# A change to a kernel

A Trainium2 kernel in Tile. Each change is traced through the code before it is run; then its result is given, and at the end why.

## The inputs

From the reference program:

~~~python
D_MODEL = 1024
BATCH = 1
SEQ = 2048
DEPTH = 1
DEC_BATCH = 1
DEC_SEQ = 32
PAST_LEN = 2048
CHUNK = 64
Q_BLOCK = 128
MIX_W = D_MODEL
LRU_W = MIX_W // 2
LRU_HEADS = 8
LRU_BLK = LRU_W // LRU_HEADS
CONV_W = 4
LRU_C = 8.0
MLA_HEADS = 8
QK_NOPE = 64
QK_ROPE = 32
V_DIM = 64
Q_LORA = D_MODEL // 4
KV_LORA = D_MODEL // 8
MLA_W = MLA_HEADS * V_DIM
IN_COLS = 2 * LRU_W + Q_LORA + KV_LORA + QK_ROPE
D_FF = 4 * D_MODEL
ROPE_BASE = 10000.0
EPS = 1e-6
ATTN_SCALE = (QK_NOPE + QK_ROPE) ** -0.5
NEG_INF = -1e30
kernel_name = "hymba_rglru_mla_streaming_step"
_drawn_inputs = setup_inputs
def setup_inputs(seed: int = 0) -> dict:
    key = jax.random.key(seed)
    ks = jax.random.split(key, 32)
    f32 = jnp.float32
    def nrm(k, shape, scale):
        return jax.random.normal(k, shape, f32) * scale
    def gain(k, n):
        return 1.0 + 0.05 * jax.random.normal(k, (DEPTH, n), f32)
    a0 = jax.random.uniform(ks[31], (DEPTH, LRU_W), f32, 0.9, 0.999)
    return {
        "x_prompt": nrm(ks[0], (BATCH, SEQ, D_MODEL), 1.0),
        "x_sample": nrm(ks[1], (DEC_BATCH, DEC_SEQ, D_MODEL), 1.0),
        "cache_ckv": nrm(ks[2], (DEPTH, DEC_BATCH, PAST_LEN, KV_LORA), 1.0),
        "cache_krope": nrm(ks[3], (DEPTH, DEC_BATCH, PAST_LEN, QK_ROPE), 0.5),
        "state_lru_h": nrm(ks[4], (DEPTH, DEC_BATCH, LRU_W), 0.5),
        "state_conv": nrm(ks[5], (DEPTH, DEC_BATCH, CONV_W - 1, LRU_W), 0.5),
        "norm_pre_mix": gain(ks[6], D_MODEL),
        "norm_post_mix": gain(ks[7], D_MODEL),
        "norm_pre_mlp": gain(ks[8], D_MODEL),
        "norm_post_mlp": gain(ks[9], D_MODEL),
        "w_in": nrm(ks[10], (DEPTH, D_MODEL, IN_COLS), D_MODEL ** -0.5),
        "conv_w": nrm(ks[11], (DEPTH, CONV_W, LRU_W), 0.5),
        "conv_b": nrm(ks[12], (DEPTH, LRU_W), 0.02),
        "lru_w_a": nrm(ks[13], (DEPTH, LRU_HEADS, LRU_BLK, LRU_BLK), LRU_BLK ** -0.5),
        "lru_b_a": nrm(ks[14], (DEPTH, LRU_W), 0.02),
        "lru_w_i": nrm(ks[15], (DEPTH, LRU_HEADS, LRU_BLK, LRU_BLK), LRU_BLK ** -0.5),
        "lru_b_i": nrm(ks[16], (DEPTH, LRU_W), 0.02),
        "lru_lambda": jnp.log(a0) - jnp.log1p(-a0),
        "q_norm": gain(ks[17], Q_LORA),
        "w_uq": nrm(ks[18], (DEPTH, Q_LORA, MLA_HEADS, QK_NOPE + QK_ROPE), Q_LORA ** -0.5),
        "kv_norm": gain(ks[19], KV_LORA),
        "w_ukv": nrm(ks[20], (DEPTH, KV_LORA, MLA_HEADS, QK_NOPE + V_DIM), KV_LORA ** -0.5),
        "w_out": nrm(ks[21], (DEPTH, MIX_W, D_MODEL), MIX_W ** -0.5),
        "w_up": nrm(ks[22], (DEPTH, D_MODEL, D_FF), D_MODEL ** -0.5),
        "w_down": nrm(ks[23], (DEPTH, D_FF, D_MODEL), D_FF ** -0.5),
    }
def setup_inputs(seed=0):
    import zlib
    import numpy as np
    out = dict(_drawn_inputs(seed))
    spreads = {}
    factors = {'cache_krope': 2.836, 'lru_b_a': 8.0, 'lru_b_i': 6.486, 'q_norm': 5.787}
    for name, (base, spread) in spreads.items():
        noise = np.random.default_rng([zlib.crc32(name.encode()), seed]).standard_normal(out[name].shape)
        drawn = base * np.exp(spread * noise) if base else spread * noise
        out[name] = __import__('jax').numpy.asarray(drawn.astype(out[name].dtype))
    for name, factor in factors.items():
        out[name] = (out[name] * factor).astype(out[name].dtype)
    return out
~~~

## The kernel

This version passes the check below. Parts that the changes do not touch are left out, as marked.

~~~python
from contextlib import ExitStack
import numpy as np
import concourse.bass as bass
import concourse.tile as tile
from concourse import mybir
F32 = mybir.dt.float32
F32R = mybir.dt.float32r
BF16 = mybir.dt.bfloat16
AF = mybir.ActivationFunctionType
ALU = mybir.AluOpType
AX = mybir.AxisListType
PSUM = bass.MemoryType.PSUM
DRAM = bass.MemoryType.DRAM
D = 1024
KD = 8
LRU = 512
G = 4
# ... lines 18 to 25 left out
EPS = 1e-6
SCALE = float((NOPE + NR) ** -0.5)
NEG = -1e30
TB = 256
def rope_consts(n_prompt, past):
# ... lines 31 to 34 left out
    rows = np.concatenate([c, c, -s, s], axis=1).astype(np.float32)
    return np.ascontiguousarray(rows)
def host_layout(**inp):
    f = {k: np.asarray(v) for k, v in inp.items()}
    xp, xs = f["x_prompt"][0], f["x_sample"][0]
# ... lines 40 to 91 left out
    rows = rope_consts(n, past)
# ... lines 93 to 95 left out
class Step:
# ... lines 97 to 111 left out
    def __init__(self, nc, tc, A, O, n_prompt, past):
        self.nc, self.tc, self.A, self.O = nc, tc, A, O
        self.n, self.past = n_prompt, past
        self.nt = n_prompt // 128
        self.nb = n_prompt // TB
        self.ntok = n_prompt + S
        b0 = 1024 if n_prompt >= 2048 else 256
        self.blocks = [(0, b0), (b0, self.ntok)]
        self.TM = max(b - a for a, b in self.blocks)
    def pool(self, ctx, name, bufs, space=None, side=None):
        kw = {} if space is None else {"space": space}
        if space is not DRAM:
            kw["reuse_waits"] = "tile"
        if side is not None:
            kw["side"] = side
        return ctx.enter_context(self.tc.tile_pool(name=name, bufs=bufs, **kw))
    def split(self, hi, lo, src, he, le):
        nc = self.nc
        if he is nc.scalar:
            r = nc.scalar.activation(out=hi, in_=src, func=AF.Copy)
        elif he is nc.gpsimd:
            r = nc.gpsimd.tensor_scalar(out=hi, in0=src, scalar1=1.0, scalar2=0.0, op0=ALU.mult, op1=ALU.add)
        else:
            r = nc.vector.tensor_copy(out=hi, in_=src)
        le.tensor_sub(lo, src, hi.bitcast(F32))
        return r
# ... lines 138 to 142 left out
    def rsqrt_mean(self, out, ss, n):
        nc = self.nc
        nc.vector.tensor_scalar(out=out, in0=ss, scalar1=1.0 / n, scalar2=EPS, op0=ALU.mult, op1=ALU.add)
        p = out.shape[0]
        nc.gpsimd.tensor_tensor(out=out, in0=out, in1=self.neg_half[:p], op=ALU.pow)
    def consts(self, ctx):
# ... lines 149 to 166 left out
        self.neg_half = p.tile([128, 1], F32, name="neg_half")
# ... lines 168 to 173 left out
        self.ident = p.tile([128, 128], F32, name="ident")
# ... lines 175 to 185 left out
        self.x1_d = self.dram.tile([self.ntok, D], F32, name="x1_d")
    def front(self, ca, cb):
        nc, A, O = self.nc, self.A, self.O
        C = NQ + NKV + NR
        xpad = TB + S + 4
        with ExitStack() as ctx:
            cwa = ExitStack()
            wp = self.pool(cwa, "wa", 1, side="right")
            tp = self.pool(ctx, "lru_t", 1)
# ... lines 195 to 205 left out
            pt = self.pool(ctx, "pt", 1, PSUM)
# ... lines 207 to 227 left out
            def load_x(b, parts=2, also=None):
                n = size(b)
                xt = xr1.tile([128, KD, TB + S], F32, name="xt_raw_t", tag="xr")
                xp = (xa, xb)[(self.nb - b) % 2]
# ... lines 232 to 234 left out
                st = KD // parts
# ... lines 236 to 246 left out
            def stats(b):
                n = size(b)
                rps = pr.tile([128, 512], F32, name="rps", tag="rps")
                for t in range((n + 127) // 128):
                    m = min(128, n - t * 128)
                    i = 2 * b + t
                    xr = rp.tile([128, D], F32, name="xrow_t", tag="xr")
                    src = A["x_rows"][i * 128 : i * 128 + 128] if m == 128 else A["xs_rows"]
                    nc.sync.dma_start(out=xr[:m], in_=src)
                    ss = t2.tile([128, 1], F32, name="ss", tag="ss")
# ... lines 257 to 297 left out
            def latents(i, o, xh, xlo, sp_t):
# ... lines 299 to 310 left out
                ss = t2.tile([128, 2], F32, name="ss2", tag="ss2")
                rs = t2.tile([128, 2], F32, name="rs2", tag="rs2")
# ... lines 313 to 344 left out
            def lat_t(i, m, o, qn, kv, k4, sp_t):
                last = i >= self.nt - TB // 128
# ... lines 347 to 433 left out
            late = []
            xl_prev = None
            nxt = None
            for b in range(self.nb):
                end = b == self.nb - 1
# ... lines 439 to 441 left out
                if b == 0:
                    piece = load_wa(0)
                    xh, xlo = load_x(0, 4, piece)
                    load_wa(1)
                    r_all = None
                else:
                    xh, xlo = nxt
                    r_all = r_next
                xl = t2.tile([128, G, 3 + xpad], F32, name="xl", tag="xl")
# ... lines 451 to 458 left out
                held = []
                def evac(m, ps):
                    nonlocal xc, gt
                    if m < 4:
                        nc.vector.tensor_mul(xl[:, m, 3 : 3 + TB], ps[:, :TB], r_all[:, :TB])
                        if end:
                            nc.vector.tensor_mul(xl[:, m, TB + 6 : TB + 6 + S], ps[:, TB:n], r_all[:, TB:n])
                        g = m
                        if g == 0:
                            xc = tp.tile([128, G, xpad], F32, name="xc", tag="xc")
                        nc.gpsimd.tensor_scalar(
                            out=xc[:, g, :w], in0=xl[:, g, 0:w], scalar1=self.conv_w(0, g),
                            scalar2=self.conv_b[:, g : g + 1], op0=ALU.mult, op1=ALU.add,
                        )
                        for k in range(1, 4):
                            nc.vector.scalar_tensor_tensor(
                                out=xc[:, g, :w], in0=xl[:, g, k : k + w], scalar=self.conv_w(k, g),
                                in1=xc[:, g, :w], op0=ALU.mult, op1=ALU.add,
                            )
                    else:
                        if m == 4:
                            gt = tp.tile([128, G, xpad], F32, name="gt", tag="gt")
                        nc.vector.tensor_mul(gt[:, m - 4, :n], ps[:, :n], r_all[:, :n])
                        if m == 7:
                            nc.scalar.activation(out=gt[:, :, :n], in_=gt[:, :, :n], func=AF.Gelu_apprx_tanh)
                            if not end:
                                warm = t2.tile([128, 1], F32, name="warm", tag="warm")
                                nc.scalar.activation(out=warm, in_=gt[:, 0, :1], func=AF.Sigmoid)
# ... lines 487 to 495 left out
                    ps = pp.tile([128, 512], F32, name="ps", tag="ps")
# ... lines 497 to 515 left out
                else:
                    cwa.close()
                    pieces = [(rp, "xr", D)] + [(xa, x, KD * TB) for x in ("hi", "lo")] + [(xr1, "xr", KD * (TB + S))]
                    free = []
                    def stage(w):
                        while not any(f.shape[1] >= w for f in free):
                            pool, tag, size_ = pieces.pop(0)
                            free.append(pool.tile([128, size_], F32, name="lraw", tag=tag))
# ... lines 524 to 593 left out
    def early(self, ca, stage, raw_q):
# ... lines 595 to 598 left out
        todo = []
# ... lines 600 to 613 left out
        ps = pool.tile([128, 512], F32, name="psk", tag=tag)
# ... lines 615 to 663 left out
        for h, raw in enumerate(stage):
# ... lines 665 to 668 left out
    def attn(self):
        nc, A, O = self.nc, self.A, self.O
        with ExitStack() as ctx:
            vp = self.pool(ctx, "v", 1)
            ptp = self.pool(ctx, "pt", self.NPT)
            st = self.pool(ctx, "st", 4)
# ... lines 675 to 735 left out
            def score_items(h, j):
                s = h % 3
                rows = [[], []]
                items = []
                def row(t):
                    i = 2 * j + t
                    nparts = -(-(i + 1) // 4)
                    cuts, k0 = [], 0
                    for x in range(nparts):
                        k1 = k0 + 128 * ((i + 1 + nparts - 1 - x) // nparts)
                        cuts.append((k0, k1))
                        k0 = k1
                    S_ = {}
                    def part(c, k0, k1):
                        def go():
# ... lines 751 to 759 left out
                            last = c == nparts - 1
# ... lines 761 to 774 left out
                            nc.scalar.activation(
                                out=p[:, :ln], in_=ps[:, :ln], func=AF.Exp, bias=nm[:, c1], scale=1.0,
                                accum_out=ls[:, c1],
# ... lines 778 to 782 left out
                    def finish(nm, ls):
                        r = st.tile([128, 1], F32, name="r", tag="r")
                        e = None
                        if nparts == 1:
                            nc.vector.reciprocal(out=r, in_=ls[:, :1])
                        else:
                            m = st.tile([128, 1], F32, name="m", tag="m")
                            e = st.tile([128, 4], F32, name="e", tag="e")
                            w = st.tile([128, 4], F32, name="w", tag="w")
                            c = slice(0, nparts)
                            nc.vector.tensor_reduce(out=m, in_=nm[:, c], axis=AX.X, op=ALU.min)
                            nc.scalar.activation(out=e[:, c], in_=nm[:, c], func=AF.Exp, bias=m, scale=-1.0)
                            nc.vector.tensor_mul(w[:, c], e[:, c], ls[:, c])
                            nc.vector.reduce_sum(r, w[:, c], axis=AX.X)
                            nc.vector.reciprocal(out=r, in_=r)
                        for x, (p, k0, k1) in enumerate(rows[t]):
                            self.seen = nc.gpsimd.tensor_scalar(
                                out=p[:, : k1 - k0], in0=p[:, : k1 - k0], scalar1=r,
                                scalar2=0.0 if e is None else e[:, x : x + 1],
                                op0=ALU.mult, op1=ALU.add if e is None else ALU.mult,
                            )
                    for c, (k0, k1) in enumerate(cuts):
                        items.append((3 * max(k1 - k0, 256) / 2.4, part(c, k0, k1)))
                row(0)
                row(1)
                return items, rows
            def weighted_steps(h, j, rows):
                def blk(t, kk):
                    for p, k0, k1 in rows[t]:
                        if k0 <= 128 * kk < k1:
                            return p[:, 128 * kk - k0 : 128 * kk - k0 + 128]
                S_ = {}
                def step(u):
                    def tr():
                        pt = ps_t.tile([128, 512], F32, name="ptp", tag="ptp")
                        if u < j:
                            order = [(2 * u, 0), (2 * u, 1), (2 * u + 1, 0), (2 * u + 1, 1)]
                            c0 = 0
                        else:
                            order = [None, (2 * u + 1, 1), (2 * u, 0), (2 * u, 1)]
# ... lines 823 to 828 left out
                        for x, o in enumerate(order):
                            if o is not None:
                                nc.tensor.transpose(
                                    out=pt[:, 128 * x : 128 * x + 128], in_=blk(o[1], o[0]), identity=self.ident
                                )
                        nc.scalar.activation(out=hi[:, c0:], in_=pt[:, c0:], func=AF.Copy)
                        nc.vector.tensor_sub(lo[:, c0:], pt[:, c0:], hi[:, c0:].bitcast(F32))
                        S_[u] = hi, lo
                    def pv():
# ... lines 838 to 840 left out
                        hi, lo = S_.pop(u)
                        kks = (2 * u, 2 * u + 1) if u < j else (2 * u + 1, 2 * u)
                        for y, part in enumerate((hi, lo)):
                            for x, kk in enumerate(kks):
# ... lines 845 to 849 left out
                        if u == j:
                            os_ = op.tile([64, 256], F32, name="os", tag="os")
                            ot = op.tile([64, 256], F32, name="ot", tag="ot")
                            nc.scalar.activation(out=ot, in_=po[64:], func=AF.Copy)
# ... lines 854 to 862 left out
            def rope_keys(s, b):
                c = slice(512 * b, 512 * b + 512)
                with self.tc.issue_after(self.seen.ins):
                    for x in (self.k_hi, self.k_lo):
                        nc.gpsimd.tensor_scalar(
                            out=x[s][64:, c], in0=x[0][64:, c].bitcast(F32), scalar1=1.0, scalar2=0.0,
                            op0=ALU.mult, op1=ALU.add,
                        )
            NJ = self.nt // 2
            qcur = {}
            qseen = set()
            def put_q(h, b, tags=None):
                qseen.add((h, b))
# ... lines 876 to 880 left out
            for u in range(NJ):
                v_after.setdefault([j for j in orders[3] if j >= u][-1], []).append(u)
            sc, steps = [], []
            for gi, (h, j) in enumerate(groups):
                it, rows = score_items(h, j)
                sc.append(it)
                steps.append((h, j, rows))
            wins = list(dict.fromkeys((h, j // 2) for h, j in groups))
            def stage_wo(k):
                if k % 2 == 0:
                    x = "hi" if k % 4 == 0 else "lo"
                    t = self.mlb.tile([128, max(self.n, 2048)], F32, name="wo_raw", tag=f"k_{x}2")
                    stage[k], stage[k + 1] = t[:, :D], t[:, D : 2 * D]
                self.load_wo(k, [stage[k]])
            stage = {}
            def extra(gi):
# ... lines 897 to 899 left out
                if h == HEADS - 1 and pos == 0:
                    own = [w for w in wins if w[0] == h]
                    for w, tags in zip(own[1:], (None, ("uk_hi", "uk_lo"), ("uv_hi", "uv_lo"))):
                        out.append((1300, lambda w=w, tags=tags: put_q(*w, tags)))
                elif gi + 1 < len(groups) and h < HEADS - 1:
                    w = wins.index((h, j // 2))
                    if self.QE == 0:
                        h2, j2 = groups[gi + 1]
                        if wins.index((h2, j2 // 2)) > w and wins[w + 1] not in self.first_q:
                            out.append((1300, lambda: put_q(*wins[w + 1])))
                    elif gi == 0 or w > wins.index((groups[gi - 1][0], groups[gi - 1][1] // 2)):
                        if wins[w + 1] not in qcur and wins[w + 1][0] < HEADS - 1 or wins[w + 1] == wins[-self.nt // 4]:
                            out.append((self.QC, lambda: put_q(*wins[w + 1])))
                for q in range(2):
                    if h == HEADS - 2 and pos == min(2 + q, NJ - 1):
                        tags = (("uk_hi", "uk_lo"), ("uv_hi", "uv_lo"))[q % 2]
                        out.append((0, lambda q=q, tags=tags: self.load_wo(4 + q, [
                            wp.tile([128, 512], F32, name="wo_raw", tag=t) for t in tags
                        ])))
                for q, k in enumerate((6, 7, 0, 1, 2, 3)):
                    if h == HEADS - 1 and pos == min(1 + q, NJ - 1):
                        out.append((0, lambda k=k: stage_wo(k)))
                if pos == 0 and h + 1 < HEADS:
                    out.append((0, lambda: load_wq(h + 1)))
                if pos == min(2, NJ - 1):
                    out.append((700, lambda: gen_q_sample(h)))
                if h < 2:
                    for b in range(nkb):
                        if pos == min(max(2, 2 * b + 1), NJ - 1):
                            out.append((0, lambda b=b: rope_keys(h + 1, b)))
                if h == 0:
                    for b in range(max(1, self.kdone), nkb):
                        if j == 2 * b - 1:
                            out.append((650, lambda b=b: gen_k(0, b)))
                if h % 2 == 1 and h + 1 < HEADS and j in kslots:
                    for b in kslots[j]:
                        out.append((650, lambda b=b: gen_k((h + 1) // 2, b)))
# ... lines 937 to 939 left out
            for b in range(nkb):
                kslots.setdefault(min(NJ - 1, 1 + b * NJ // (nkb + 1)), []).append(b)
# ... lines 942 to 946 left out
            events = [(-1e9, n, x[1]) for n, x in enumerate(sc[0])]
            t0 = 0
            tr, pv = [], []
            for gi, (h, j, rows) in enumerate(steps):
                its = (extra(gi + 1) + sc[gi + 1]) if gi + 1 < len(groups) else []
                span = STEP * (j + 1) + sum(c for c, _ in its)
                acc = 0
                tot = sum(c for c, _ in its) or 1
                for c, e in its:
                    events.append((t0 + span * acc / tot - self.LEAD, len(events), e))
                    acc += c
                if h == 0:
                    for i in (2 * j, 2 * j + 1):
                        events.append((t0 - self.VL, len(events), lambda i=i: gen_v(0, i)))
                for u, (f, g) in enumerate(weighted_steps(h, j, rows)):
                    tr.append(f)
                    pv.append(g)
                    p = len(pv) - 1
                    events.append((t0 + span * u / (j + 1), len(events), p))
                t0 += span
            events.sort(key=lambda e: e[:2])
# ... lines 968 to 970 left out
            for _, _, e in events:
# ... lines 972 to 974 left out
                while n_tr < min(len(pv), e + 1 + self.AHEAD):
# ... lines 976 to 979 left out
    def sample_steps(self, ctx):
# ... lines 981 to 984 left out
        kp = self.pool(ctx, "sk", 1)
        t2 = self.pool(ctx, "st2", 2)
        ps_o = self.pool(ctx, "ps_o", 1, PSUM)
        ps_t = self.pool(ctx, "ps_t", 1, PSUM)
# ... lines 989 to 1005 left out
        def load():
            nc.sync.dma_start(out=ukt, in_=A["w_ukt"])
            nc.sync.dma_start(out=uv, in_=A["w_uv"])
            for b in range(0, past, 512):
                c = slice(b, min(past, b + 512))
# ... lines 1011 to 1013 left out
                nc.scalar.activation(out=kr[64:, c], in_=raw[64:, :w], func=AF.Copy)
                nc.vector.tensor_sub(kr[:64, c], raw[64:, :w], kr[64:, c].bitcast(F32))
            for b in range(0, past, 512):
                c = slice(b, min(past, b + 512))
# ... lines 1018 to 1022 left out
                self.split(kv_hi[:, i0:i1], kv_lo[:, i0:i1], raw[:, : i1 - i0], nc.scalar, nc.vector)
            self.split(ktn[0], ktn[1], self.lat_s[:, 0], nc.gpsimd, nc.vector)
            new = slice(past, nk)
            nc.scalar.activation(out=kr[64:, new], in_=self.lat_s[64:, 1], func=AF.Copy)
            nc.vector.tensor_sub(kr[:64, new], self.lat_s[64:, 1], kr[64:, new].bitcast(F32))
            self.split(kvn[0][:S], kvn[1][:S], self.kvs_rows, nc.gpsimd, nc.vector)
            q = self.qs[64:].rearrange("p h s -> p (h s)")
            nc.scalar.activation(out=qb[64:], in_=q, func=AF.Copy)
            nc.vector.tensor_sub(qa[64:], q, qb[64:].bitcast(F32))
            nc.scalar.activation(out=qa[:64], in_=q, func=AF.Copy)
        def queries():
# ... lines 1034 to 1038 left out
            nc.scalar.activation(out=ql[0], in_=pq, func=AF.Copy)
            nc.vector.tensor_sub(ql[1], pq, ql[0].bitcast(F32))
        def scores(m, c):
            k0, k1 = cuts[c]
            mc = slice(128 * m, 128 * m + 128)
            ps = ps_t.tile([128, 512], F32, name="pss", tag="pt")
            k2 = min(k1, past)
            for a, b, hi, lo in ((k0, k2, kt_hi[:, k0:k2], kt_lo[:, k0:k2]), (past, k1, ktn[0], ktn[1])):
                if a < b:
                    o = ps[:, a - k0 : b - k0]
# ... lines 1049 to 1051 left out
            src = ps[:, : k1 - k0]
            nc.vector.tensor_reduce(out=nm[m][:, c : c + 1], in_=src, axis=AX.X, op=ALU.max, negate=True)
            nc.scalar.activation(
                out=p_all[m][:, k0:k1], in_=src, func=AF.Exp, bias=nm[m][:, c : c + 1], scale=1.0,
                accum_out=ls[m][:, c : c + 1],
            )
            if c == npart - 1:
# ... lines 1059 to 1062 left out
                nc.scalar.activation(out=e, in_=nm[m], func=AF.Exp, bias=mn, scale=-1.0)
# ... lines 1064 to 1066 left out
                nc.vector.tensor_scalar(out=w, in0=e, scalar1=mn, scalar2=None, op0=ALU.mult)
                for x, (a, b) in enumerate(cuts):
                    nc.gpsimd.tensor_scalar(
                        out=p_all[m][:, a:b], in0=p_all[m][:, a:b], scalar1=w[:, x : x + 1], scalar2=0.0,
                        op0=ALU.mult, op1=ALU.add,
                    )
        parts = {}
        def turn(u):
            kks = [k for k in (u, u + 1) if k <= nkt]
            pt = ps_t.tile([128, 2, 2, 128], F32, name="ptp", tag="pt")
            hi = t2.tile([128, 2, 256], F32R, name="pt_hi", tag="pt_hi")
            lo = t2.tile([128, 2, 256], F32R, name="pt_lo", tag="pt_lo")
            for x, kk in enumerate(kks):
                kw = min(128, nk - 128 * kk)
                for m in range(2):
                    nc.tensor.transpose(
                        out=pt[:kw, x, m], in_=p_all[m][:, 128 * kk : 128 * kk + kw], identity=self.ident
                    )
            kw = min(128, nk - 128 * kks[0])
            src = pt[:kw, : len(kks)].rearrange("p a b c -> p a (b c)")
            nc.scalar.activation(out=hi[:kw, : len(kks)], in_=src, func=AF.Copy)
            nc.vector.tensor_sub(lo[:kw, : len(kks)], src, hi[:kw, : len(kks)].bitcast(F32))
            parts[u] = kks, kw, hi, lo
        def weigh(u):
# ... lines 1091 to 1093 left out
            kks, kw, hi, lo = parts.pop(u)
            for x, kk in enumerate(kks):
                vh, vl = (kv_hi[:, kk], kv_lo[:, kk]) if kk < nkt else (kvn[0][:kw], kvn[1][:kw])
                self.mm3(po, vh, vl, hi[:kw, x], lo[:kw, x], kk == 0, kk == nkt)
            if kks[-1] == nkt:
                nc.scalar.activation(out=ol, in_=po, func=AF.Copy)
        def values():
# ... lines 1101 to 1107 left out
            nc.scalar.activation(out=ov, in_=pv, func=AF.Copy)
            nc.sync.dma_start(out=self.o_d[:, self.n :].rearrange("(h v) t -> v h t", v=64), in_=ov)
        out = [queries] + [lambda m=m, c=c: scores(m, c) for m in range(2) for c in range(npart)]
        us = list(range(0, nkt + 1, 2))
        out.append(lambda: turn(0))
        for u, v in zip(us, us[1:] + [None]):
            out.append(lambda u=u, v=v: (weigh(u), v is not None and turn(v)))
        out.append(values)
        return load, out
    def sample_keys(self, stage):
        self.kt = [
            self.mlb.tile([128, max(self.n, 2048)], F32R, name="kt", tag=f"k_{x}2") for x in ("hi", "lo")
        ]
        for q, b in enumerate(range(0, self.past, 512)):
            c = slice(b, min(self.past, b + 512))
            w = c.stop - c.start
            raw = stage(q)
            self.nc.sync.dma_start(out=raw[:, :w], in_=self.A["ckv_t"][:, c])
            self.split(self.kt[0][:, c], self.kt[1][:, c], raw[:, :w], self.nc.scalar, self.nc.gpsimd)
    def wout(self, ca, cb):
        nc, A = self.nc, self.A
        nt0 = self.blocks[0][1] // 128
# ... lines 1130 to 1136 stand in the diff
            m = 128 if i < self.nt else S
            t = slice(128 * i, 128 * i + m)
            raw = rows.tile([128, KD, 128], F32, name="mx_raw", tag="raw")
            nc.sync.dma_start(out=raw[:, :4, :m], in_=self.ylru_d[:, t].rearrange("(k p) t -> p k t", p=128))
            self.seen = nc.sync.dma_start(
                out=raw[:, 4:, :m], in_=self.o_d[:, t].rearrange("(k p) t -> p k t", p=128)
            )
            hi = rows.tile([128, KD, 128], F32R, name="mx_hi", tag="hi", bufs=3)
            lo = rows.tile([128, KD, 128], F32R, name="mx_lo", tag="lo", bufs=3)
            self.split(hi[:, :, :m], lo[:, :, :m], raw[:, :, :m], nc.gpsimd, nc.vector)
            return hi, lo
        def tile_(i, keep):
            m = 128 if i < self.nt else S
            hi, lo = ready.pop(i) if i in ready else load(i)
            ps = pp.tile([128, 2, 512], F32, name="ps", tag="ps")
            order = [4, 5, 6, 7, 0, 1, 2, 3]
            for x in range(2):
                c = slice(512 * x, 512 * x + 512)
                for q, k in enumerate(order):
# ... lines 1156 to 1159 left out
            xr = rows.tile([128, D], F32, name="xr", tag="xr", bufs=2)
            nc.sync.dma_start(out=xr[:m], in_=A["x_rows"][128 * i : 128 * i + m] if i < self.nt else A["xs_rows"])
            x1 = rows.tile([128, D], F32, name="x1", tag="x1", bufs=2)
            ss = tp.tile([128, 1], F32, name="ss", tag="ss")
            rs = tp.tile([128, 1], F32, name="rs", tag="rs")
            pf = ps[:m].rearrange("p a b -> p (a b)")
            nc.scalar.activation(out=x1[:m], in_=pf, func=AF.Square, accum_out=ss[:m])
            self.rsqrt_mean(rs[:m], ss[:m], D)
            nc.vector.scalar_tensor_tensor(
                out=x1[:m], in0=pf, scalar=rs[:m], in1=g_post[:m], op0=ALU.mult, op1=ALU.mult
            )
            (nc.vector if keep else nc.gpsimd).tensor_tensor(out=x1[:m], in0=x1[:m], in1=xr[:m], op=ALU.add)
            nc.gpsimd.dma_start(out=self.x1_d[128 * i : 128 * i + m], in_=x1[:m])
            ss2 = tp.tile([128, 1], F32, name="ss2", tag="ss2")
            nc.scalar.activation(out=xr[:m], in_=x1[:m], func=AF.Square, accum_out=ss2[:m])
            self.rsqrt_mean(self.rstd[:m, i : i + 1], ss2[:m], D)
            if keep:
                nc.scalar.activation(out=xr[:m], in_=x1[:m], func=AF.Copy, scale=self.rstd[:m, i : i + 1])
                self.late.append((128 * i, lambda: self.x2_tile(xr, 128 * i, m)))
# ... lines 1179 to 1181 left out
        first, last = pairs(range(NJ - 1, j0 - 1, -1)), pairs(range(j0 - 1, -1, -1))
        self.late = []
        ready = {i: load(i) for i in first[:2]}
        load_s, work = self.sample_steps(cs)
        with self.tc.issue_after(self.seen.ins):
            nc.sync.dma_start(out=g_post, in_=A["g_rows"][:, :D].to_broadcast([128, D]))
            load_s()
        slots = 4 * len(first)
        for n, i in enumerate(first):
            for q, _ in enumerate(tile_(i, False)):
                at = 4 * n + q - 4
                while at >= 0 and work and len(work) > max(0, slots - 5 - at):
                    work.pop(0)()
                if at >= 0 and work:
                    work.pop(0)()
        for f in work:
            f()
        cs.close()
        cb.close()
        self.xp = self.pool(self.cx, "x2", 1)
        self.wur = self.pool(self.cx, "wur", 2)
        self.wup = self.pool(self.cx, "wup", 2)
        self.x2_alloc()
        for i in last[:1] + [self.nt] + last[1:]:
            for q, _ in enumerate(tile_(i, i < nt0)):
                if q == 2 and self.late:
                    self.late.pop(0)[1]()
        cw.close()
        ca.close()
# ... lines 1211 to 1228 stand in the diff
            hp = self.pool(ctx, "h", GF + 1, side="right")
            tp = self.pool(ctx, "mt", 2, side="right")
# ... lines 1231 to 1237 stand in the diff
                return [(i, min(128, b - a - i)) for i in range(0, b - a, 128)]
            def up(f, chunks):
                raw = self.wur.tile([128, KD, 128], F32, name="wu_raw", tag="wur")
                nc.sync.dma_start(out=raw, in_=A["w_up"][f])
                wh = self.wup.tile([128, KD, 128], F32R, name="wu_hi", tag="wuh")
                wl = self.wup.tile([128, KD, 128], F32R, name="wu_lo", tag="wul")
# ... lines 1244 to 1250 stand in the diff
                nc.sync.dma_start(out=raw, in_=A["w_down"][f])
                dh = rows.tile([128, D], F32R, name="wd_hi", tag="hi", bufs=GF + 1)
                dl = rows.tile([128, D], F32R, name="wd_lo", tag="lo", bufs=GF + 1)
                self.split(dh, dl, raw, nc.gpsimd, nc.vector)
                grp[f] = dh, dl, hh, hl
                for t in chunks:
                    n = t.stop - t.start
                    ps = pu.tile([128, 512], F32, name="psu", tag="psu")[:, :n]
                    for k in range(KD):
                        self.mm3(ps, wh[:, k], wl[:, k], self.xh[:, k, t], self.xl[:, k, t], k == 0, k == KD - 1)
                    r = tp.tile([128, 512], F32, name="r", tag="r")[:, :n]
                    nc.scalar.activation(out=r, in_=ps, func=AF.Relu)
                    nc.scalar.activation(out=hh[:, t], in_=r, func=AF.Square)
                    nc.vector.tensor_mul(r, r, r)
                    nc.vector.tensor_sub(hl[:, t], r, hh[:, t].bitcast(F32))
                    yield
            def down(f0, chunks, ya, by_chunk=False, ahead=1):
                g = [grp.pop(f0 + x) for x in range(GF)]
                todo = [(m, t) for m in range(KD) for t in chunks]
                if by_chunk:
                    todo = [(m, t) for t in chunks for m in range(KD)]
                while todo:
                    some = [
                        (m, t, pd.tile([128, 512], F32, name="psd", tag="psd")[:, : t.stop - t.start])
                        for m, t in todo[:ahead]
                    ]
                    todo, ahead = todo[ahead:], 1
                    for x, (dh, dl, hh, hl) in enumerate(g):
                        for m, t, ps in some:
                            dc = slice(128 * m, 128 * m + 128)
                            self.mm3(ps, dh[:, dc], dl[:, dc], hh[:, t], hl[:, t], x == 0, x == GF - 1)
                    for m, t, ps in some:
                        if f0 == 0:
                            nc.scalar.activation(out=ya[:, m, t], in_=ps, func=AF.Copy)
                        else:
                            nc.vector.tensor_add(ya[:, m, t], ps, ya[:, m, t])
                        yield t
            def x2_next(a, i, m):
                xr = rows.tile([128, D], F32, name="xr", tag="xr", bufs=2)
# ... lines 1290 to 1314 stand in the diff
            for n, (a, b) in enumerate(self.blocks):
                T = b - a
                last = n + 1 == len(self.blocks)
                outs = tiles(a, b)
                nch = -(-T // 512)
                cw = T // nch
                assert cw * nch == T
                chunks = [slice(c * cw, c * cw + cw) for c in range(nch)]
                if n == 0:
                    chunks.reverse()
                ya = yp.tile([128, KD, TM], F32, name="ya", tag="ya")
                first = [up(0, chunks), up(1, chunks)]
                for t in chunks:
                    while any(i < t.stop for i, _ in late if i >= t.start):
# ... lines 1329 to 1345 stand in the diff
                    else:
                        x2 = []
                        if n + 1 < len(self.blocks):
                            self.x2_alloc()
# ... lines 1350 to 1377 stand in the diff
        ca, cb = ExitStack(), ExitStack()
        self.front(ca, cb)
        self.attn()
        self.wout(ca, cb)
        self.mlp()
def main_front(self):
    with self.tc.manual_schedule(engines={mybir.EngineType.PE}):
        with ExitStack() as ca:
            self.front(ca, ca)
def main_attn(self):
    with self.tc.manual_schedule(engines={mybir.EngineType.PE}):
        ca, cb = ExitStack(), ExitStack()
        self.front(ca, cb)
        self.attn()
        cb.close()
        ca.close()
Step.main_front = main_front
Step.main_attn = main_attn
Step.main = main
def kernel(**inputs):
# ... lines 1398 to 1403 left out
    A = {k: nc.dram_tensor(k, v.shape, mybir.dt.from_np(v.dtype), kind="ExternalInput").ap() for k, v in arrays.items()}
    outs = {
        "y": (n + S, D), "ckv": (n + S, NKV), "kr": (n + S, NR), "h_out": (128, 2, G), "conv_out": (128, 2, G, 3),
    }
    O = {k: nc.dram_tensor(k, s, F32, kind="ExternalOutput").ap() for k, s in outs.items()}
    with tile.TileContext(nc) as tc:
        with ExitStack() as ctx:
            st = Step(nc, tc, A, O, n, past)
            st.consts(ctx)
            main(st)
    r = run_bass_kernel_spmd(nc, [arrays], core_ids=[0]).results[0]
    y, ckv, kr, h, cv = (r[k] for k in ("y", "ckv", "kr", "h_out", "conv_out"))
    hs = [np.ascontiguousarray(h[:, q].T).reshape(1, 1, LRU) for q in range(2)]
# ... lines 1417 to 1421 left out
~~~

## The check

Each version is built for the chip and then run in the instruction-level simulator with its race detector on. The run must end, and the outputs must be finite and agree with the reference within bounds. A version can fail by a data race, a semaphore race, a deadlock, NaN or inf, wrong values, a read of memory that it has not written, or a refusal by the build. The simulator fills memory that was never written with NaN and refuses most reads of bytes that still belong to an earlier tile. Tile gives a tile its slot at its first write; tiles of one tag take their slots in the order in which the code first writes them, while other ready work may be reordered; a deadlock over slots is found when the kernel is built.

## Change 1, to the kernel above

~~~diff
--- before.py
+++ after.py
@@ -1130,7 +1130,7 @@
         cw, cs, self.cx = ExitStack(), ExitStack(), ExitStack()
         self.rows = rows = self.pool(self.cx, "rows", 1)
         tp = self.pool(self.cx, "wo_t", 2)
-        self.pt = self.pool(self.cx, "pt", 1, PSUM)
+        self.pt = self.pool(self.cx, "pt", 2, PSUM)
         pp = self.pool(cw, "pp", 2, PSUM)
         g_post = self.cp.tile([128, D], F32, name="g_post", tag="keep")
         def load(i):
@@ -1211,18 +1211,24 @@
     def x2_alloc(self):
         self.xh = self.xp.tile([128, KD, self.TM], F32R, name="x2_hi", tag="xh")
         self.xl = self.xp.tile([128, KD, self.TM], F32R, name="x2_lo", tag="xl")
-    def x2_tile(self, xn, i, m):
+    def half(self):
+        return self.pt.tile([128, KD // 2, 128], F32, name="pst", tag="pst")
+    def x2_tile(self, xn, i, m, half=None):
         nc = self.nc
-        ps = self.pt.tile([128, KD, 128], F32, name="pst", tag="pst")
-        for k in range(KD):
-            nc.tensor.transpose(
-                out=ps[:, k, :m], in_=xn[:m, 128 * k : 128 * k + 128], identity=self.ident[:m, :m]
-            )
-        nc.scalar.activation(out=self.xh[:, :, i : i + m], in_=ps[:, :, :m], func=AF.Copy)
-        nc.vector.tensor_sub(self.xl[:, :, i : i + m], ps[:, :, :m], self.xh[:, :, i : i + m].bitcast(F32))
+        t = slice(i, i + m)
+        for k0 in (0, KD // 2):
+            ps = (half or self.half)()
+            ks = slice(k0, k0 + KD // 2)
+            for k in range(KD // 2):
+                nc.tensor.transpose(
+                    out=ps[:, k, :m], in_=xn[:m, 128 * (k0 + k) : 128 * (k0 + k) + 128], identity=self.ident[:m, :m]
+                )
+            nc.scalar.activation(out=self.xh[:, ks, t], in_=ps[:, :, :m], func=AF.Copy)
+            nc.vector.tensor_sub(self.xl[:, ks, t], ps[:, :, :m], self.xh[:, ks, t].bitcast(F32))
     def mlp(self):
         nc, A, O = self.nc, self.A, self.O
         TM, GF = self.TM, 2
+        st, ident = self, self.ident
         with ExitStack() as ctx:
             rows = self.rows
             yp = self.pool(ctx, "ya", 1, side="right")
@@ -1231,7 +1237,6 @@
             pd = self.pool(ctx, "pd", 3, PSUM)
             cu = ExitStack()
             pu = self.pool(cu, "pu", 3, PSUM)
-            pts = [self.pt]
             g_post = self.cp.tile([128, D], F32, name="g_mlp_post", tag="keep")
             nc.sync.dma_start(out=g_post, in_=A["g_rows"][:, D : 2 * D].to_broadcast([128, D]))
             def tiles(a, b):
@@ -1244,7 +1249,7 @@
                 nc.gpsimd.tensor_tensor(
                     out=raw, in0=raw, in1=self.g_mlp[:, :, None].to_broadcast([128, KD, 128]), op=ALU.mult
                 )
-                self.split(wh, wl, raw, nc.scalar, nc.vector)
+                self.split(wh, wl, raw, nc.scalar, nc.vector if f < 2 else nc.gpsimd)
                 hh = hp.tile([128, TM], F32R, name="hh", tag="hh")
                 hl = hp.tile([128, TM], F32R, name="hl", tag="hl")
                 raw = rows.tile([128, D], F32, name="wd_raw", tag="raw")
@@ -1290,25 +1295,117 @@
                 nc.sync.dma_start(out=xr[:m], in_=self.x1_d[a + i : a + i + m])
                 q = (a + i) // 128
                 nc.scalar.activation(out=xr[:m], in_=xr[:m], func=AF.Copy, scale=self.rstd[:m, q : q + 1])
-                self.x2_tile(xr, i, m)
+                self.x2_tile(
+                    xr, i, m, lambda: pu.tile([128, 512], F32, name="psx", tag="psu").rearrange("p (k t) -> p k t", t=128)
+                )
+            class Out:
+                def __init__(self, ya, a, i, m):
+                    self.ya, self.i, self.m = ya, i, m
+                    self.rows = slice(a + i, a + i + m)
+                    self.xr = rows.tile([128, D], F32, name="xr", tag="xr", bufs=2)
+                    nc.sync.dma_start(out=self.xr[:m], in_=st.x1_d[self.rows])
+                    self.yo = rows.tile([128, D], F32, name="yo", tag="x1", bufs=2)
+                    self.ss = tp.tile([128, 3], F32, name="ss", tag="ss")
+                    self.rs = tp.tile([128, 1], F32, name="rs", tag="rs")
+                def turn(self, ps, k):
+                    nc.tensor.transpose(out=ps[: self.m], in_=self.ya[:, k, self.i : self.i + self.m], identity=ident)
+                def evac(self, ps, k0, k1, q):
+                    m, c = self.m, slice(128 * k0, 128 * k1)
+                    ps = ps[:m].rearrange("p a b -> p (a b)")
+                    sq = tp.tile([128, 512], F32, name="sq", tag="sq", bufs=1)
+                    nc.scalar.activation(
+                        out=sq[:m, : c.stop - c.start], in_=ps, func=AF.Square, scale=D**-0.5,
+                        accum_out=self.ss[:m, q : q + 1],
+                    )
+                    nc.vector.tensor_mul(self.yo[:m, c], ps, g_post[:m, c])
+                def half(self, x):
+                    ps = st.half()
+                    for k in range(4):
+                        self.turn(ps[:, k], 4 * x + k)
+                    self.evac(ps, 4 * x, 4 * x + 4, x)
+                def norm(self, q):
+                    rs, ss = self.rs[: self.m], self.ss[: self.m]
+                    nc.vector.tensor_scalar(
+                        out=rs, in0=ss[:, 0:1], scalar1=ss[:, 1:2], scalar2=EPS, op0=ALU.add, op1=ALU.add
+                    )
+                    return rs
+                def power(self):
+                    rs = self.rs[: self.m]
+                    nc.gpsimd.tensor_tensor(out=rs, in0=rs, in1=st.neg_half[: self.m], op=ALU.pow)
+                def finish(self, c, dve, dma):
+                    m = self.m
+                    yo, xr = self.yo[:m, c], self.xr[:m, c]
+                    if dve:
+                        nc.vector.scalar_tensor_tensor(
+                            out=yo, in0=yo, scalar=self.rs[:m], in1=xr, op0=ALU.mult, op1=ALU.add
+                        )
+                    else:
+                        nc.scalar.activation(out=yo, in_=yo, func=AF.Copy, scale=self.rs[:m])
+                        nc.gpsimd.tensor_tensor(out=yo, in0=yo, in1=xr, op=ALU.add)
+                    dma.dma_start(out=O["y"][self.rows, c], in_=yo)
             def out_tile(ya, a, i, m, last):
-                xr = rows.tile([128, D], F32, name="xr", tag="xr", bufs=2)
-                nc.sync.dma_start(out=xr[:m], in_=self.x1_d[a + i : a + i + m])
-                pts.append(pts.pop(0))
-                ps = pts[0].tile([128, KD, 128], F32, name="psy", tag="pst")
-                for k in range(KD):
-                    nc.tensor.transpose(out=ps[:m, k], in_=ya[:, k, i : i + m], identity=self.ident)
-                pf = ps[:m].rearrange("p a b -> p (a b)")
-                yo = rows.tile([128, D], F32, name="yo", tag="x1", bufs=2)
-                ss = tp.tile([128, 1], F32, name="ss", tag="ss")
-                rs = tp.tile([128, 1], F32, name="rs", tag="rs")
-                nc.scalar.activation(out=yo[:m], in_=pf, func=AF.Square, accum_out=ss[:m])
-                self.rsqrt_mean(rs[:m], ss[:m], D)
-                nc.vector.scalar_tensor_tensor(
-                    out=yo[:m], in0=pf, scalar=rs[:m], in1=g_post[:m], op0=ALU.mult, op1=ALU.mult
-                )
-                nc.vector.tensor_add(yo[:m], yo[:m], xr[:m])
-                (nc.sync if last else nc.gpsimd).dma_start(out=O["y"][a + i : a + i + m], in_=yo[:m])
+                o = []
+                def one():
+                    o.append(Out(ya, a, i, m))
+                    o[0].half(0)
+                def two():
+                    o[0].half(1)
+                    o[0].norm(2)
+                    o[0].power()
+                    o[0].finish(slice(0, D), not last, nc.sync if last else nc.gpsimd)
+                return [one, two]
+            def down_last(f, ya, a, T, outs):
+                c = 384 if T > 1024 else 0
+                tail = slice(c, c + 256)
+                ds = [slice(c + 256, T)] + ([slice(0, c)] if c else []) + [tail]
+                fill = []
+                ends = None
+                held = {}
+                for q, t in enumerate(down(f, ds, ya, True, 3)):
+                    m = q % KD
+                    if t == tail:
+                        if m == 0:
+                            ends = [Out(ya, a, i, n) for i, n in outs if t.start <= i < t.stop]
+                        turns(ends, held, m - 1, fill)
+                    if fill:
+                        fill.pop(0)()
+                        if len(fill) >= KD - m:
+                            fill.pop(0)()
+                    if m == KD - 1 and t != tail:
+                        for i, n in outs:
+                            if t.start <= i < t.stop:
+                                fill += out_tile(ya, a, i, n, True)
+                turns(ends, held, KD - 1, fill)
+                for o in ends:
+                    o.power()
+                A_, B_ = ends
+                h = (slice(0, 512), slice(512, D))
+                B_.finish(h[1], False, nc.sync)
+                A_.finish(h[0], True, nc.sync)
+                A_.finish(h[1], True, nc.sync)
+                B_.finish(h[0], True, nc.sync)
+            def turns(ends, held, k, fill):
+                if k < 0:
+                    return
+                for x, o in enumerate(ends):
+                    y = k // 4
+                    if k % 4 == 0:
+                        if x and y:
+                            while fill:
+                                fill.pop(0)()
+                            held[x, y] = st.half()
+                        else:
+                            held[x, y] = pe.tile([128, 4, 128], F32, name=f"end{x}{y}")
+                    o.turn(held[x, y][:, k % 4], k)
+                for x, o in enumerate(ends):
+                    if k == 3:
+                        o.evac(held[x, 0], 0, 4, 0)
+                    if k == 6:
+                        o.evac(held[x, 1][:, :3], 4, 7, 1)
+                        o.norm(2)
+                    if k == 7:
+                        o.evac(held[x, 1][:, 3:], 7, 8, 2)
+                        nc.vector.tensor_add(o.rs[: o.m], o.rs[: o.m], o.ss[: o.m, 2:3])
             grp = {}
             fill = []
             late = self.late
@@ -1329,17 +1426,19 @@
                         late.pop(0)[1]()
                     for u in first:
                         next(u)
-                        if late:
-                            late.pop(0)[1]()
-                        elif fill:
-                            fill.pop(0)()
+                        for _ in range(2):
+                            if fill:
+                                fill.pop(0)()
+                    while late:
+                        late.pop(0)[1]()
                 for u in first:
                     next(u, None)
                 for f in range(0, KF, GF):
                     def run_up(f):
                         for _ in up(f, chunks):
-                            if fill:
-                                fill.pop(0)()
+                            for _ in range(2):
+                                if fill:
+                                    fill.pop(0)()
                     end = f + GF == KF
                     if not end:
                         run_up(f + 2)
@@ -1350,28 +1449,23 @@
                             c, d = self.blocks[n + 1]
                             x2 = [lambda i=i, m=m, c=c: x2_next(c, i, m) for i, m in tiles(c, d)]
                             x2.pop(0)()
-                    ds = sorted(chunks, key=lambda t: t.start)
                     if end and last:
-                        ds = [slice(x, min(T, x + 384)) for x in range(0, T, 384)]
                         cu.close()
-                        pts.append(self.pool(ctx, "pt2", 1, PSUM))
-                    for q, t in enumerate(down(f, ds, ya, end and last, 3 if end else 1)):
+                        pe = self.pool(ctx, "pe", 1, PSUM)
+                        down_last(f, ya, a, T, outs)
+                        break
+                    for q, t in enumerate(down(f, sorted(chunks, key=lambda t: t.start), ya, False, 3 if end else 1)):
                         if end and x2 and q % 2 == 1:
                             x2.pop(0)()
                         elif fill:
                             fill.pop(0)()
-                        if end and last and q % KD == KD - 1:
-                            while outs and sum(outs[0]) <= t.stop:
-                                i, m = outs.pop(0)
-                                fill.append(lambda ya=ya, a=a, i=i, m=m: out_tile(ya, a, i, m, True))
                     while end and x2:
                         x2.pop(0)()
                     if not end:
                         run_up(f + 3)
-                for i, m in outs:
-                    fill.append(lambda ya=ya, a=a, i=i, m=m: out_tile(ya, a, i, m, False))
-            for f in fill:
-                f()
+                if not last:
+                    for i, m in outs:
+                        fill += out_tile(ya, a, i, m, False)
         self.cx.close()
 def main(self):
     with self.tc.manual_schedule(engines={mybir.EngineType.PE}):
~~~

### Trace

1. Hunks in order.
   - `self.pt` goes to `bufs` 2, and tag `pst` now holds `[128, 4, 128]` tiles.
   - `x2_tile` works in two halves, from `self.half` or a passed allocator.
   - `pts` goes away.
   - In `up`, the low half of the weight split moves to GpSimd for `f >= 2`.
   - `x2_next` takes `psu` banks.
   - A new class `Out` uses `xr`, `x1`, `ss [128,3]`, `rs` and a new `sq`. `out_tile` returns two closures.
   - `down_last` and `turns` are new, with a pool `pe`.
   - `late` and `fill` are drained differently. The final `for f in fill` loop is gone.

2. PSUM banks. One `[128, 4, 128]` fp32 tile is 4*128*4 = 2048 bytes, one bank. In `mlp`, `pt` takes 2, `pd` 3 and `pu` 3, which makes 8. After `cu.close()`, `pe` holds `end00`, `end10` and `end01`, one buffer each under its own name. Tile (x=1, y=1) comes from `st.half()`. That is 2 + 3 + 3 = 8 banks. In `wout`, `pt` was one two-bank tile and is now two one-bank tiles, so its total is the same. Space in PSUM closes.

3. Is the moved `tensor_sub` legal on GpSimd? `wl`, `raw` and `wh` are SBUF tiles, and `self.split(wh, wl, raw, nc.scalar, ...)` touches no PSUM. The Trainium skill's PSUM page bars GpSimd only from PSUM. `Out.evac` reads PSUM with ScalarE and VectorE, one PSUM input each. `finish` uses GpSimd on `yo` and `xr` only. Operands are legal.

4. `late` at the start of block 0. Each `tile_` with `keep` appends one entry, and the next tile pops one at `q == 2`, so one entry remains. It belongs to the last pair, which has low indices. Chunks are reversed to [512:1024], [0:512]. The first chunk's `next(u)` reads columns 512 to 1023, and `while late` drains before the second chunk. No `xr` is allocated between, because `fill` is empty. The write of `xh` therefore precedes its read in program order, and Tile sees the dependency.

5. `x2_next` at the end of block 0. `up` is finished for f=31 (`run_up(f + 3)` at f=28), so `psu` banks are idle. Each call allocates two `psu` tiles and evacuates each in turn. Three slots suffice.

6. `fill` carried into block 1. Block 0 gives 8 tiles, 16 closures. Block 1 has T = 2080 - 1024 = 1056, nch 3, cw 352. The `first` loop pops 3*2*2 = 12, and `run_up(2)` pops the other 4 of its possible 6. All reads of the old `ya` are thus issued before `down(0)` writes the new `ya` (pool `bufs` 1). In each pair `one` then `two`, only one `Out` is open at a time, so `xr` and `x1` with `bufs=2` rotate freely.

7. Arithmetic of `Out`. `Square` with `scale=D**-0.5` accumulates the mean directly. `norm` forms ss0 + ss1 + EPS. For the ends, q=1 covers columns 512 to 895 and q=2 covers 896 to 1023, added by `nc.vector.tensor_add(o.rs..., o.ss[..., 2:3])`. Then `yo * rs + xr`, where `yo` already holds ps*g. The values agree with the old formula. At k=7 a transpose writes a bank read at k=6. It is one tile, so Tile orders it, and `first_mm` clears bits, not data.

8. `down_last` by hand. T = 1056 > 1024 gives c = 384, so `ds` = [640:1056], [0:384], [384:640]. Widths 416, 384 and 256 fit one bank. `down(..., True, 3)` yields once per (m, t) in order, 24 times.
   - q=0..7: `fill` is empty; at q=7 tiles 640, 768, 896 and 1024 add 8 closures.
   - q=8..15: one pop each, leaving 7, 6, 5, ... 0. The test `len(fill) >= KD - m` compares 7>=8, 6>=7, ... 0>=1 and never holds. At q=15, tiles 0, 128 and 256 add 6 closures.
   
   So the tail starts with three whole tiles still pending; call them F0, F1, F2.

9. Tail, q=16 (m=0). `ends = [Out(ya, a, i, n) ...]` builds A (384) and B (512). Each constructor allocates tag `xr` and at once issues `dma_start(out=self.xr[:m], ...)`. A and B therefore take both `xr` slots (`bufs=2`). Then `fill.pop(0)()` runs F0's `one`, whose constructor issues the third `xr` write. It needs A's slot or B's. Who frees that slot? A's only reads of `xr` are in `A_.finish(...)`, after the loop.

10. Could A's finish still run early, since other engines may be reordered? That depends on A's `yo`, tag `x1`, also `bufs=2`. First writes of `x1` in code order:
   - m=0: F0 `one`, `evac` writes F0.yo.
   - m=1: F0 `two`.
   - m=2: F1 `one` writes F1.yo.
   - m=3: F1 `two`.
   - m=4: `turns(..., 3, ...)` does `o.evac(held[x, 0], 0, 4, 0)` for A and B, writing A.yo and B.yo; afterwards F2 `one`.
   
   A.yo, third in this run of the tag, needs the slot of F0.yo or of F1.yo.

11. When is F0.yo released? After its store in `finish`, which follows `nc.gpsimd.tensor_tensor(out=yo, in0=yo, in1=xr, op=ALU.add)`. That add needs F0.xr to be loaded. The cycle is:
   - F0.xr waits for A.xr or B.xr to be released, A.xr by A.finish.
   - A.finish reads A.yo.
   - A.yo waits for the slot of F0.yo or of F1.yo.
   - F0.yo waits for F0.finish, which reads F0.xr, and F1.yo waits for F1.finish, which reads F1.xr, first written after F0.xr.

   B does not open it. B.xr is likewise read only in `B_.finish`, and B.yo queues behind A.yo. Reordering within the scheduler does not help, since tiles of one tag are first written in code order. The `while fill` drain in `turns` at k=4 comes at m=5, after `ends` already own the `xr` slots.

12. Remaining places. `sq` adds 2 KiB to pool `mt`; the SBUF total cannot be formed from the printed lines. `pst` in the tail is taken by F closures, then by `held[1, 1]`; that order alone would be sound.

13. Weighing. The slot cycle of step 11 follows from counts fixed by n=2048 and S=32 and is certain on every schedule. The small SBUF growth is only a possibility. The forecast is a deadlock over slots of `xr` and `x1`, found when the kernel is built.

Verdict before the run: it deadlocks (chance of passing: 5 in 100).

### Result

The version deadlocked.

~~~text
DeadlockException: Deadlock detected!
Tile xr_26150 (needed by I-26151, InstDMACopy from kernel.py::1306) is waiting for a slot of tag 'xr' (without tag= or offset=, a tile's tag is its name) of pool 'rows' (bufs=2); all of that tag's slots are held by xr_26140, xr_26145.
Tile yo_26142 (needed by I-26246, InstTensorTensor from kernel.py::1320) is waiting for a slot of tag 'x1' of pool 'rows' (bufs=2); all of that tag's slots are held by yo_26152, yo_26200.
Tile pst_26286 (needed by I-26287, InstMatmult from kernel.py::1311) is waiting for a slot of tag 'pst' (without tag= or offset=, a tile's tag is its name) of pool 'pt' (bufs=2); all of that tag's slots are held by pst_26255, pst_26273.
Tile ss_26253 (needed by I-26261, InstActivation from kernel.py::1316) is waiting for a slot of tag 'ss' (without tag= or offset=, a tile's tag is its name) of pool 'mt' (bufs=2); all of that tag's slots are held by ss_26143, ss_26148.
If the tiles on a line above must be live at the same time, raise bufs= for their tag or give some of them another tag.
  line 1503, in kernel: with tile.TileContext(nc) as tc:
~~~

## Trying a fix

Step 11 found this cycle: `xr_26150` is F0's, held off by the ends' `xr_26140` and `xr_26145`; `yo_26142` is A's, behind `yo_26152` and `yo_26200`. The repair must let F2 finish claiming slots before either end claims `xr`, `x1` or `ss`.

~~~diff
--- before.py
+++ after.py
@@ -1304,5 +1304,4 @@
                     self.rows = slice(a + i, a + i + m)
                     self.xr = rows.tile([128, D], F32, name="xr", tag="xr", bufs=2)
-                    nc.sync.dma_start(out=self.xr[:m], in_=st.x1_d[self.rows])
                     self.yo = rows.tile([128, D], F32, name="yo", tag="x1", bufs=2)
                     self.ss = tp.tile([128, 3], F32, name="ss", tag="ss")
@@ -1312,4 +1311,6 @@
                 def evac(self, ps, k0, k1, q):
                     m, c = self.m, slice(128 * k0, 128 * k1)
+                    if q == 0:
+                        nc.sync.dma_start(out=self.xr[:m], in_=st.x1_d[self.rows])
                     ps = ps[:m].rearrange("p a b -> p (a b)")
                     sq = tp.tile([128, 512], F32, name="sq", tag="sq", bufs=1)
@@ -1398,4 +1399,6 @@
                             held[x, y] = pe.tile([128, 4, 128], F32, name=f"end{x}{y}")
                     o.turn(held[x, y][:, k % 4], k)
+                while fill and k == 3:
+                    fill.pop(0)()
                 for x, o in enumerate(ends):
                     if k == 3:
~~~

First writes of `xr`, `x1`, `ss` and `rs` now run F0, F1, F2, A, B. Draining at k=3 also closes a second cycle: F2's `ss` behind both ends' `ss` while `held[1, 1]` waits for a `pst` slot that F2 holds. No tile or byte is added, and both `pst` slots can be freed before k=4 without later transposes. A fault beyond the deadlock, in unprinted lines or values, remains possible but less likely. Chance of passing: 87 in 100.

The patched version passed the check.

The pass bears out the new order of first writes: the patch cures the fault, and `sq` fits in this build. The patched version was not run on a chip. "The repair must let F2 finish claiming slots" is too strong: more slots could also serve. The patch gives up the ends' early `xr` loads and lets F2 be issued before their first `evac`. No run tested any of the three hunks alone.

## Why change 1 failed

The deciding rule comes from the code and the message: a tag's slot is freed only after the last use of the tile in it. Tiles that are first written early and last used after a loop can therefore hold their slots against the tiles that the loop first writes under the same tags: they do when that last use itself waits, directly or through other tiles, for one of those tiles. With `bufs=2`, two ends leave no slot of `xr` until a `finish` of theirs, and A's `finish` waits through `yo` for an `x1` slot that F0 cannot free without its own `xr`.

The second fault crosses tags and pools. A PSUM tile's slot is not free until its evacuation has run, and `evac` also writes `ss` through `accum_out`. A shortage of `ss` in SBUF thus becomes a shortage of `pst` in PSUM. The PE order is manual, so a transpose that waits for `pst` likely holds back the later transposes that the ends need before they can free `ss`.

Before the change, `out_tile` issued one output tile completely, from its load to its store, before it opened the next.

On a chip. The build stops while the instructions are being ordered, so no program exists and nothing reaches a chip.

The trace in hindsight. The forecast was right, and steps 9 to 11 decided it.

Step 12 misses a fault with "that order alone would be sound". The patched version keeps that order of `pst` and passes, but for change 1 the trace never counted tag `ss`, whose shortage keeps F2's two `pst` tiles from being evacuated, so `held[1, 1]` gets no slot. The patched version keeps two slots and closes this by draining `fill` at k=3, before the ends first write `ss`.

Step 4's "low indices" rests on the left-out definition of `pairs`. The patched version, which keeps `sq` and adds no tile, settles the SBUF total left open in step 12.

To carry over. When a change first writes some tiles early and last uses them only after a loop that first writes others of the same tags, count the live tiles of every tag, small statistics included, against `bufs`. Follow each waiting first write to the last use that would free its slot.
